# Relative-bias table: one packed load on the scalar queue, its matmuls moved to the kernel's start, its PSUM copy moved to the vector engine

A Trainium2 kernel in raw Bass, reviewed for correctness before it was run.

## The reference

~~~python
import math
import jax, jax.numpy as jnp
from jax import lax
import numpy as np
D_MODEL = 1024
BATCH = 1
SEQ = 256
DEPTH = 1
ATTN_HEADS = 8
ATTN_HEAD_DIM = D_MODEL // ATTN_HEADS
ATTN_WIDTH = ATTN_HEADS * ATTN_HEAD_DIM
MOBA_BLOCK = 256
MOBA_TOPK = 3
MOBA_Q_CHUNK = 32
REL_BUCKETS = 32
REL_MAX_DIST = 1024
SSM_INNER = 2 * D_MODEL
SSM_HEAD_DIM = 64
SSM_HEADS = SSM_INNER // SSM_HEAD_DIM
SSM_GROUPS = 4
SSM_HEADS_PER_GROUP = SSM_HEADS // SSM_GROUPS
SSM_STATE = 128
SSM_CONV = 4
SSM_CHUNK = 256
SSM_CONV_DIM = SSM_INNER + 2 * SSM_GROUPS * SSM_STATE
MEM_LEN = 256
MEM_HEADS = 4
MEM_HEAD_DIM = D_MODEL // MEM_HEADS
MEM_WIDTH = MEM_HEADS * MEM_HEAD_DIM
N_BRANCHES = 3
FFN_HIDDEN = ((8 * D_MODEL // 3 + 255) // 256) * 256
FFN_CONV = 3
NORM_EPS = 1e-6
IN_SIZES = (ATTN_WIDTH, ATTN_WIDTH, ATTN_WIDTH, SSM_INNER, SSM_CONV_DIM, SSM_HEADS, MEM_WIDTH, N_BRANCHES * D_MODEL)
IN_WIDTH = ATTN_WIDTH * 3 + SSM_INNER + SSM_CONV_DIM + SSM_HEADS + MEM_WIDTH + N_BRANCHES * D_MODEL
kernel_name = 'hybrid_moba_ssd_memory_gated_block'
def rms_norm(x, g):
    xf = x.astype(jnp.float32)
    y = xf * lax.rsqrt(jnp.mean(xf * xf, axis=-1, keepdims=True) + NORM_EPS)
    return (y * g.astype(jnp.float32)).astype(x.dtype)
def gated_group_rms_norm(y, z, g):
    v = y.astype(jnp.float32) * jax.nn.silu(z.astype(jnp.float32))
    shp = v.shape
    v = v.reshape(shp[:-1] + (SSM_GROUPS, shp[-1] // SSM_GROUPS))
    v = v * lax.rsqrt(jnp.mean(v * v, axis=-1, keepdims=True) + NORM_EPS)
    return (v.reshape(shp) * g.astype(jnp.float32)).astype(z.dtype)
def causal_dwconv(x, w, b):
    k_w, c = w.shape
    y = lax.conv_general_dilated(x, w[:, None, :].astype(x.dtype), window_strides=(1,),
                                 padding=[(k_w - 1, 0)], dimension_numbers=('NWC', 'WIO', 'NWC'),
                                 feature_group_count=c)
    return y + b.astype(x.dtype)
def t5_bucket(dist):
    n = jnp.maximum(dist, 0)
    max_exact = REL_BUCKETS // 2
    nf = jnp.maximum(n, max_exact).astype(jnp.float32)
    large = max_exact + (jnp.log(nf / max_exact) / math.log(REL_MAX_DIST / max_exact)
                         * (REL_BUCKETS - max_exact)).astype(jnp.int32)
    large = jnp.minimum(large, REL_BUCKETS - 1)
    return jnp.where(n < max_exact, n, large)
def moba_attention(q, k, v, rel_bias):
    bsz, s_len, n_h, d_h = q.shape
    nb = -(-s_len // MOBA_BLOCK)
    s_pad = nb * MOBA_BLOCK
    pad = s_pad - s_len
    q, k, v = [jnp.pad(t, ((0, 0), (0, pad), (0, 0), (0, 0))).transpose(0, 2, 1, 3) for t in (q, k, v)]
    kb = k.reshape(bsz, n_h, nb, MOBA_BLOCK, d_h)
    vb = v.reshape(bsz, n_h, nb, MOBA_BLOCK, d_h)
    k_mean = jnp.mean(kb.astype(jnp.float32), axis=3)
    q_blk = jnp.arange(s_pad) // MOBA_BLOCK
    gate = jnp.einsum('bhsd,bhnd->bhsn', q.astype(jnp.float32), k_mean)
    fully_past = jnp.arange(nb)[None, :] < q_blk[:, None]
    gate = jnp.where(fully_past, gate, -jnp.inf)
    topk = min(MOBA_TOPK, nb)
    _, sel = lax.top_k(gate, topk)
    scale = d_h ** -0.5
    bias_tab = rel_bias.T
    b_idx = jnp.arange(bsz)[:, None, None]
    h_idx = jnp.arange(n_h)[None, :, None]
    j = jnp.arange(MOBA_BLOCK)
    def one_chunk(ci):
        start = ci * MOBA_Q_CHUNK
        q_c = lax.dynamic_slice_in_dim(q, start, MOBA_Q_CHUNK, axis=2).astype(jnp.float32) * scale
        sel_c = lax.dynamic_slice_in_dim(sel, start, MOBA_Q_CHUNK, axis=2)
        qpos = start + jnp.arange(MOBA_Q_CHUNK)
        own = start // MOBA_BLOCK
        valid = jnp.arange(topk) < own
        sel_flat = sel_c.reshape(bsz, n_h, MOBA_Q_CHUNK * topk)
        k_sel = kb[b_idx, h_idx, sel_flat].reshape(bsz, n_h, MOBA_Q_CHUNK, topk, MOBA_BLOCK, d_h)
        v_sel = vb[b_idx, h_idx, sel_flat].reshape(bsz, n_h, MOBA_Q_CHUNK, topk, MOBA_BLOCK, d_h)
        k_own = lax.dynamic_index_in_dim(kb, own, axis=2, keepdims=False)
        v_own = lax.dynamic_index_in_dim(vb, own, axis=2, keepdims=False)
        dist_sel = qpos[:, None, None] - (sel_c[..., None] * MOBA_BLOCK + j)
        bias_sel = bias_tab[h_idx[..., None, None], t5_bucket(dist_sel)]
        s_sel = jnp.einsum('bhqd,bhqkjd->bhqkj', q_c, k_sel.astype(jnp.float32)) + bias_sel
        s_sel = jnp.where(valid[:, None], s_sel, -jnp.inf)
        dist_own = qpos[:, None] - (own * MOBA_BLOCK + j)[None, :]
        s_own = jnp.einsum('bhqd,bhjd->bhqj', q_c, k_own.astype(jnp.float32)) + bias_tab[:, t5_bucket(dist_own)]
        s_own = jnp.where(dist_own >= 0, s_own, -jnp.inf)
        s_all = jnp.concatenate([s_sel.reshape(bsz, n_h, MOBA_Q_CHUNK, topk * MOBA_BLOCK), s_own], axis=-1)
        p = jax.nn.softmax(s_all, axis=-1)
        p_sel = p[..., :topk * MOBA_BLOCK].reshape(bsz, n_h, MOBA_Q_CHUNK, topk, MOBA_BLOCK)
        p_own = p[..., topk * MOBA_BLOCK:]
        o = (jnp.einsum('bhqkj,bhqkjd->bhqd', p_sel, v_sel.astype(jnp.float32))
             + jnp.einsum('bhqj,bhjd->bhqd', p_own, v_own.astype(jnp.float32)))
        return o.astype(v.dtype)
    out = lax.map(one_chunk, jnp.arange(s_pad // MOBA_Q_CHUNK))
    out = out.transpose(1, 0, 3, 2, 4).reshape(bsz, s_pad, n_h * d_h)
    return out[:, :s_len]
def ssd_chunked_scan(xh, dt, a_neg, bm, cm, d_skip):
    bsz, s_len = xh.shape[:2]
    L = SSM_CHUNK
    nc = -(-s_len // L)
    pad = nc * L - s_len
    xf = xh.astype(jnp.float32)
    def chunks(t, tail):
        t = jnp.pad(t, [(0, 0), (0, pad)] + [(0, 0)] * (t.ndim - 2))
        return jnp.moveaxis(t.reshape((bsz, nc, L) + tail), 1, 0)
    x_c = chunks(xf * dt[..., None], (SSM_GROUPS, SSM_HEADS_PER_GROUP, SSM_HEAD_DIM))
    a_c = chunks(dt * a_neg, (SSM_GROUPS, SSM_HEADS_PER_GROUP))
    b_c = chunks(bm.astype(jnp.float32), (SSM_GROUPS, SSM_STATE))
    c_c = chunks(cm.astype(jnp.float32), (SSM_GROUPS, SSM_STATE))
    causal = jnp.tril(jnp.ones((L, L), dtype=bool))
    def step(state, inp):
        xc, ac, bc, cc = inp
        acs = jnp.cumsum(ac, axis=1)
        seg = acs[:, :, None] - acs[:, None, :]
        decay = jnp.exp(jnp.where(causal[None, :, :, None, None], seg, -jnp.inf))
        cb = jnp.einsum('blgn,bsgn->blsg', cc, bc)
        y_diag = jnp.einsum('blsg,blsgh,bsghp->blghp', cb, decay, xc)
        y_off = jnp.einsum('blgn,bghpn->blghp', cc, state) * jnp.exp(acs)[..., None]
        decay_end = jnp.exp(acs[:, -1:] - acs)
        new_state = (state * jnp.exp(acs[:, -1])[..., None, None]
                     + jnp.einsum('bsgn,bsgh,bsghp->bghpn', bc, decay_end, xc))
        return new_state, y_diag + y_off
    state0 = jnp.zeros((bsz, SSM_GROUPS, SSM_HEADS_PER_GROUP, SSM_HEAD_DIM, SSM_STATE), jnp.float32)
    _, ys = lax.scan(step, state0, (x_c, a_c, b_c, c_c))
    y = jnp.moveaxis(ys, 0, 1).reshape(bsz, nc * L, SSM_HEADS, SSM_HEAD_DIM)[:, :s_len]
    return y + d_skip.astype(jnp.float32)[:, None] * xf
def memory_cross_attention(qm, mem, mem_norm_g, w_mem_kv):
    bsz, s_len = qm.shape[:2]
    kv = rms_norm(mem, mem_norm_g) @ w_mem_kv
    km, vm = jnp.split(kv, 2, axis=-1)
    km = km.reshape(bsz, -1, MEM_HEADS, MEM_HEAD_DIM).astype(jnp.float32)
    vm = vm.reshape(bsz, -1, MEM_HEADS, MEM_HEAD_DIM).astype(jnp.float32)
    s = jnp.einsum('bshd,bmhd->bhsm', qm.astype(jnp.float32) * MEM_HEAD_DIM ** -0.5, km)
    p = jax.nn.softmax(s, axis=-1)
    o = jnp.einsum('bhsm,bmhd->bshd', p, vm)
    return o.reshape(bsz, s_len, MEM_WIDTH).astype(qm.dtype)
def hybrid_layer(h, mem, rel_bias, mix_norm_g, w_in, b_gate, ssm_conv_w, ssm_conv_b, ssm_dt_bias,
                 ssm_A_log, ssm_D, ssm_norm_g, mem_norm_g, w_mem_kv, w_br_attn, w_br_ssm, w_br_mem,
                 w_out, ffn_norm_g, w_ffn_up, ffn_conv_w, ffn_conv_b, w_ffn_down):
    bsz, s_len, _ = h.shape
    u = rms_norm(h, mix_norm_g)
    proj = u @ w_in
    split_points = []
    acc = 0
    for sz in IN_SIZES[:-1]:
        acc += sz
        split_points.append(acc)
    q, k, v, z, xbc, dt_raw, qm, gate_logits = jnp.split(proj, split_points, axis=-1)
    hs = (bsz, s_len, ATTN_HEADS, ATTN_HEAD_DIM)
    o_attn = moba_attention(q.reshape(hs), k.reshape(hs), v.reshape(hs), rel_bias)
    xbc = jax.nn.silu(causal_dwconv(xbc, ssm_conv_w, ssm_conv_b))
    xs, bm, cm = jnp.split(xbc, [SSM_INNER, SSM_INNER + SSM_GROUPS * SSM_STATE], axis=-1)
    dt = jax.nn.softplus(dt_raw.astype(jnp.float32) + ssm_dt_bias.astype(jnp.float32))
    a_neg = -jnp.exp(ssm_A_log.astype(jnp.float32))
    y = ssd_chunked_scan(xs.reshape(bsz, s_len, SSM_HEADS, SSM_HEAD_DIM), dt, a_neg,
                         bm.reshape(bsz, s_len, SSM_GROUPS, SSM_STATE),
                         cm.reshape(bsz, s_len, SSM_GROUPS, SSM_STATE), ssm_D)
    o_ssm = gated_group_rms_norm(y.reshape(bsz, s_len, SSM_INNER), z, ssm_norm_g)
    o_mem = memory_cross_attention(qm.reshape(bsz, s_len, MEM_HEADS, MEM_HEAD_DIM), mem, mem_norm_g, w_mem_kv)
    gates = jax.nn.sigmoid((gate_logits + b_gate).reshape(bsz, s_len, N_BRANCHES, D_MODEL))
    merged = (gates[:, :, 0] * (o_attn @ w_br_attn) + gates[:, :, 1] * (o_ssm @ w_br_ssm)
              + gates[:, :, 2] * (o_mem @ w_br_mem))
    h = h + merged @ w_out
    hid = causal_dwconv(rms_norm(h, ffn_norm_g) @ w_ffn_up, ffn_conv_w, ffn_conv_b)
    g_ff, up = jnp.split(hid, 2, axis=-1)
    return h + (jax.nn.silu(g_ff) * up) @ w_ffn_down
def setup_inputs(seed: int = 0) -> dict:
    key = jax.random.key(seed)
    ks = jax.random.split(key, 24)
    f32 = jnp.float32
    def nrm(k, shape, scale):
        return jax.random.normal(k, shape, f32) * scale
    L = DEPTH
    D = D_MODEL
    F2 = 2 * FFN_HIDDEN
    dt0 = jnp.exp(jax.random.uniform(ks[8], (L, SSM_HEADS), f32, math.log(1e-3), math.log(1e-1)))
    return {
        'x': nrm(ks[0], (BATCH, SEQ, D), 1.0),
        'mem': nrm(ks[1], (BATCH, MEM_LEN, D), 1.0),
        'rel_bias': nrm(ks[2], (REL_BUCKETS, ATTN_HEADS), 0.3),
        'mix_norm_g': 1.0 + nrm(ks[3], (L, D), 0.05),
        'w_in': nrm(ks[4], (L, D, IN_WIDTH), D ** -0.5),
        'b_gate': nrm(ks[5], (L, N_BRANCHES * D), 0.1),
        'ssm_conv_w': nrm(ks[6], (L, SSM_CONV, SSM_CONV_DIM), SSM_CONV ** -0.5),
        'ssm_conv_b': nrm(ks[7], (L, SSM_CONV_DIM), 0.02),
        'ssm_dt_bias': dt0 + jnp.log(-jnp.expm1(-dt0)),
        'ssm_A_log': jnp.log(jax.random.uniform(ks[9], (L, SSM_HEADS), f32, 1.0, 16.0)),
        'ssm_D': 1.0 + nrm(ks[10], (L, SSM_HEADS), 0.1),
        'ssm_norm_g': 1.0 + nrm(ks[11], (L, SSM_INNER), 0.05),
        'mem_norm_g': 1.0 + nrm(ks[12], (L, D), 0.05),
        'w_mem_kv': nrm(ks[13], (L, D, 2 * MEM_WIDTH), D ** -0.5),
        'w_br_attn': nrm(ks[14], (L, ATTN_WIDTH, D), ATTN_WIDTH ** -0.5),
        'w_br_ssm': nrm(ks[15], (L, SSM_INNER, D), SSM_INNER ** -0.5),
        'w_br_mem': nrm(ks[16], (L, MEM_WIDTH, D), MEM_WIDTH ** -0.5),
        'w_out': nrm(ks[17], (L, D, D), D ** -0.5),
        'ffn_norm_g': 1.0 + nrm(ks[18], (L, D), 0.05),
        'w_ffn_up': nrm(ks[19], (L, D, F2), D ** -0.5),
        'ffn_conv_w': nrm(ks[20], (L, FFN_CONV, F2), FFN_CONV ** -0.5),
        'ffn_conv_b': nrm(ks[21], (L, F2), 0.02),
        'w_ffn_down': nrm(ks[22], (L, FFN_HIDDEN, D), FFN_HIDDEN ** -0.5),
        'final_norm_g': 1.0 + nrm(ks[23], (D,), 0.05),
    }
def reference(x, mem, rel_bias, mix_norm_g, w_in, b_gate, ssm_conv_w, ssm_conv_b, ssm_dt_bias, ssm_A_log,
              ssm_D, ssm_norm_g, mem_norm_g, w_mem_kv, w_br_attn, w_br_ssm, w_br_mem, w_out, ffn_norm_g,
              w_ffn_up, ffn_conv_w, ffn_conv_b, w_ffn_down, final_norm_g):
    h = x
    for l in range(DEPTH):
        h = hybrid_layer(h, mem, rel_bias, mix_norm_g[l], w_in[l], b_gate[l], ssm_conv_w[l], ssm_conv_b[l],
                         ssm_dt_bias[l], ssm_A_log[l], ssm_D[l], ssm_norm_g[l], mem_norm_g[l], w_mem_kv[l],
                         w_br_attn[l], w_br_ssm[l], w_br_mem[l], w_out[l], ffn_norm_g[l], w_ffn_up[l],
                         ffn_conv_w[l], ffn_conv_b[l], w_ffn_down[l])
    return rms_norm(h, final_norm_g)
_drawn_inputs = setup_inputs
def setup_inputs(seed=0):
    import zlib
    import numpy as np
    out = dict(_drawn_inputs(seed))
    spreads = {}
    factors = {'b_gate': 2.681,
     'ssm_conv_b': 12.764,
     'mem_norm_g': 8.0,
     'ffn_conv_b': 11.756,
     'rel_bias': 7.014,
     'ssm_D': 4.634,
     'ssm_norm_g': 7.461,
     'ffn_norm_g': 4.865}
    for name, (base, spread) in spreads.items():
        noise = np.random.default_rng([zlib.crc32(name.encode()), seed]).standard_normal(out[name].shape)
        drawn = base * np.exp(spread * noise) if base else spread * noise
        out[name] = __import__('jax').numpy.asarray(drawn.astype(out[name].dtype))
    for name, factor in factors.items():
        out[name] = (out[name] * factor).astype(out[name].dtype)
    return out
~~~

## The kernel before

This version passed the check below.

Parts that the change does not touch are left out, as marked.

~~~python
import numpy as np
import concourse.bass as bass
from concourse import mybir
F32 = mybir.dt.float32
F32R = mybir.dt.float32r
ALU = mybir.AluOpType
ACT = mybir.ActivationFunctionType
AX = mybir.AxisListType.X
P = 128
KB = 1024
EPS = 1e-6
MASKED = -1e30
D = 1024
T = 256
NT = T // P
KT = D // P
HEADS, DH = 8, 128
BUCKETS, MAX_DIST = 32, 1024
SSM = 2 * D
SHD = 64
SHEADS = SSM // SHD
GROUPS, STATE = 4, 128
HPG = SHEADS // GROUPS
GC = SSM // GROUPS
GT = GC // P
TAPS = 4
CONV_T = (SSM + 2 * GROUPS * STATE) // P
MHEADS, MDH = 4, 256
FFN = 2816
FTAPS = 3
FT = FFN // P
F_STEPS = FFN // 256
QC, KC, VC = 0, D, 2 * D
ZC = 3 * D
XC = ZC + SSM
BC = XC + SSM
CC = BC + GROUPS * STATE
DTC = CC + GROUPS * STATE
QMC = DTC + SHEADS
GATEC = QMC + D
SLOTS = 3
Q = 32
CW = 256
CHUNK = KT * CW
RW = 2 * CW
HK = KT // 2
V_BANKS, G1_BANKS, OUT_BANKS, H_BANKS = (2, 5), (0, 7), ((2, 3), (6, 7)), (4, 5, 0, 3)
SUM_BANKS, GATE_BANKS = (0, 1), (6, 7)
Y_PARTS = ((0, 0, 512, 4), (0, 512, 512, 5), (1, 0, 512, 6), (1, 512, 256, 1), (1, 768, 256, 3))
Y_STAT = (6, 7, 8, 9, 0)
X_HALVES = ((4, 0), (5, 0), (6, 0), (7, 0), (1, 0), (2, 0), (3, 0), (4, T))
SSM_BANKS = SUM_BANKS, (2, 3)
LAG = 2 * P - 1
BIAS_W = 3 * P
RA, RB, RC, RD, RE, RF, RG = 0, 8, 12, 16, 20, 24, 26
RL = RG + F_STEPS - 2
MERGE = [(half, kind, kh) for half in range(2) for kind, n in (("ssm", 4), ("gate0", 2), ("attn", 2), ("gate2", 2),
                                                               ("mem", 2)) for kh in range(n)]
MIDDLE = len(MERGE) // 2 + 1
LAST = {"ssm": 3, "gate0": 1, "attn": 1, "gate2": 1, "mem": 1}
DT_STEPS = 15
ATANH = (0.6666666663487307, 0.4000001361856799, 0.2857015771328347, 0.22267825103576466, 0.1743618998736301, 0.20882213339364528)
def constants():
    p, c = np.arange(P)[:, None], np.arange(P)[None, :]
    upper = (c >= p).astype(np.float32)
    ones = np.ones((P, P), np.float32)
    square = np.concatenate([np.eye(P, dtype=np.float32), upper, ones, upper, ones], axis=1)
    dist = LAG - np.arange(BIAS_W)
    n = np.maximum(dist, 0)
    half = BUCKETS // 2
    far = np.maximum(n, half).astype(np.float32)
    large = half + (np.log(far / np.float32(half)) / np.float32(np.log(MAX_DIST / half))
                    * np.float32(BUCKETS - half)).astype(np.int32)
    bucket = np.where(n < half, n, np.minimum(large, BUCKETS - 1))
    table = np.zeros((BUCKETS + 1, BIAS_W), np.float32)
    table[:BUCKETS] = bucket[None, :] == np.arange(BUCKETS)[:, None]
    table[BUCKETS] = np.where(dist < 0, np.float32(MASKED), np.float32(0))
    return square, table, np.ones((1, HEADS), np.float32)
def build(nc, x, mem, rel_bias, w_in, b_gate, w_mem_kv, w_br_attn, w_br_ssm, w_br_mem, w_out, w_ffn_up, w_ffn_down,
          final_norm_g, square, table, one_row, mem_cols, mix_cols, columns, out):
    base = -(-nc.sbuf_base // 64) * 64
    def place(name, at, shape, dtype=F32):
        return nc.alloc_sbuf_tensor_at(name, [P, *shape], dtype, offset=base + int(at * KB))
    w_raw = place("w_raw", 0, [SLOTS, CHUNK])
    w_hi = place("w_hi", 24, [SLOTS, CHUNK], F32R)
    w_lo = place("w_lo", 48, [SLOTS, CHUNK], F32R)
    tok_hi = place("tok_hi", 72, [KT, T], F32R)
    tok_lo = place("tok_lo", 80, [KT, T], F32R)
    sq = place("square_c", 88, [5 * P])
    ident, tri_wide, ones = sq[:, 0:P], sq[:, P:3 * P], sq[:, 4 * P:5 * P]
    cb_mask = sq[:, P:4 * P]
    table_s = place("table_s", 90.5, [BIAS_W])
    relb = place("relb", 92, [HEADS])
    widths = ((TAPS + 1) * CONV_T, 2 * KT + SSM // P, SSM // P, 4 * 2 * FT, 2 * SHEADS)
    params = place("params", 95, [sum(widths)])
    ends = [sum(widths[:n + 1]) for n in range(len(widths))]
    cols_conv, cols_gate, cols_skip, cols_up, dt_rows = (params[:, e - w:e] for e, w in zip(ends, widths))
    cols_conv = cols_conv.rearrange("p (a c) -> p a c", a=TAPS + 1)
    cols_up = cols_up.rearrange("p (a c) -> p a c", a=4)
    dt_rows = dt_rows.rearrange("p (a h) -> p a h", a=2)
    stat = place("stat", 97.25, [NT * 5])
    pow_c = place("pow_c", 97.3125, [NT * GROUPS])
    zero_s = place("zero_s", 99.46875, [P // 2])
    group_rstd = place("group_rstd", 99.71875, [NT * GROUPS])
    soft = place("soft", 97.375, [4, 4])
    msoft = place("msoft", 97.4375, [4, NT])
    R = 100
    a_neg = place("a_neg", 97.5, [SHEADS])
# ... lines 109 to 138 left out
    acs_row = place("acs_row", R + 21.5, [P])
    bias_row = place("bias_row", R + 22.5, [P])
    acs_b = place("acs_b", R + 24, [SHEADS, T])
    decay = place("decay", R + 56, [HPG, 3 * P])
# ... lines 143 to 154 left out
    m_factor = place("m_factor", R + 36, [T])
    bias_t = place("bias_t", R + 24, [HEADS, 3 * P])
    mem_x = place("mem_x", R + 88, [KT, T])
    mem_nat = place("mem_nat", R + 36, [NT, D])
# ... lines 159 to 192 left out
    ps = nc.alloc_psum_tensor("ps", [P, 8, 512], F32)
    acs_d = nc.dram_tensor("acs_d", (SHEADS, T), F32, kind="Internal").ap()
    group_d = nc.dram_tensor("group_d", (GROUPS, T), F32, kind="Internal").ap()
    factor_d = nc.dram_tensor("factor_d", (GROUPS, T), F32, kind="Internal").ap()
    m_factor_d = nc.dram_tensor("m_factor_d", (T,), F32, kind="Internal").ap()
    bias_once = nc.dram_tensor("bias_once", (HEADS, BIAS_W), F32, kind="Internal").ap()
    bias_d = nc.dram_tensor("bias_d", (HEADS, P, BIAS_W), F32, kind="Internal").ap()
# ... lines 200 to 269 left out
    def split_hi(act, r, s, first=False):
        act.wait_ge(loaded[s], 32 * (r + 1) if s else 32 * r)
        if not first:
            act.wait_ge(gemm_done[s], r)
        act.activation(w_hi[:, s, :], w_raw[:, s, :], ACT.Copy).then_inc(hi_ready[s], 1)
    def split_lo(dve, r, s):
        dve.wait_ge(hi_ready[s], r + 1)
# ... lines 277 to 296 left out
    def three(pe, o, a, b, start, stop, **kw):
        pe.matmul(o, a[0], b[0], start=start, stop=False, **kw)
        pe.matmul(o, a[0], b[1], start=False, stop=False, **kw)
        return pe.matmul(o, a[1], b[0], start=False, stop=stop, **kw)
    def wide_part(pe, s, t, kh, bank, hi, lo, last=1):
        for k in range(HK):
            cut, w = slice(t * P, (t + 1) * P), slice(k * RW, (k + 1) * RW)
            mm = three(pe, ps[:, bank, :], (hi[:, kh * HK + k, cut], lo[:, kh * HK + k, cut]),
                       (w_hi[:, s, w], w_lo[:, s, w]), kh == 0 and k == 0, kh == last and k == HK - 1)
        return mm
    def gemm_wide(pe, r, kh, hi, lo):
        pe.wait_ge(lo_ready[2], r + 2)
# ... lines 309 to 313 left out
    def down_part(pe, s, t, hi, lo, first=False):
        for half in range(2):
            for k in range(2):
                cut, w = slice(t * P, (t + 1) * P), slice(k * D + half * 512, k * D + half * 512 + 512)
                mm = three(pe, ps[:, 4 + 2 * t + half, :], (hi[:, k, cut], lo[:, k, cut]),
                           (w_hi[:, s, w], w_lo[:, s, w]), first and k == 0, False, skip_group_check=True)
        return mm
    def down_end(pe, n):
        t, c0, width, bank = Y_PARTS[n]
        for k in range(2):
            cut, w = slice(t * P, (t + 1) * P), slice(k * D + c0, k * D + c0 + width)
            mm = three(pe, ps[:, bank, 0:width], (end_hi[:, k, cut], end_lo[:, k, cut]), (w_hi[:, 0, w], w_lo[:, 0, w]),
                       bank < 4 and k == 0, False, skip_group_check=True)
        return mm
    def open_bank(pe, b):
        z = zero_s[:].bitcast(mybir.dt.bfloat16)
        pe.matmul(ps[:, b, :].rearrange("p (a n) -> p a n", n=P), z, z.unsqueeze(1).to_broadcast([P, 4, P]),
                  start=True, stop=False, skip_group_check=True)
    def keep_warm(pe, n):
        z = zero_s[:].bitcast(mybir.dt.bfloat16)
        for _ in range(n):
            pe.matmul(ps[:, 3, :].rearrange("p (a n) -> p a n", n=P), z, z.unsqueeze(1).to_broadcast([P, 4, P]),
                      start=True, stop=True)
    def turn(pe, src, k, t, bank):
        o = (k % 2) * T + t * P
        return pe.transpose(ps[:, bank, o:o + P], src[:, t, k * P:(k + 1) * P], ident)
    def x_half(k):
        bank, at = X_HALVES[k]
        return ps[:, bank, at:at + T]
    def part_of(w, j):
        return w[:, 0, :].rearrange("p (k n) -> p k n", k=KT)[:, :, j * P:(j + 1) * P]
    def halfcols(n):
        return slice(n % 2 * (D // 2), (n % 2 + 1) * (D // 2))
    def attend_bank(n):
        return (7, 7, 2, 6)[n - 1]
    def halves(b):
        return ps[:, b, :].rearrange("p (a n) -> p a n", a=2)
    def on_all(v, n):
        return v.rearrange("(a d) -> a d", a=1).to_broadcast([P, n])
    def rows(v):
        return v.rearrange("(c p) -> c p", p=P)
    def conv_tile(s, j, g):
        return GROUPS * GT + GROUPS * j + g if s == 0 else GT * g + 2 * (s - 1) + j
    with nc.Block() as block:
        @block.sync
        def _(sp):
            wi = w_in[0]
            x_tiles = x[0].rearrange("(t p) d -> p t d", p=P)
            sp.dma_start(x_nat[:, 0, 0:D], x_tiles[:, 0, :]).then_inc(x_in[0], 16)
            sp.dma_start(x_nat[:, 1, 0:D], x_tiles[:, 1, :]).then_inc(x_in[1], 16)
            sp.dma_start(cols_mix[:], mix_cols).then_inc(gain_in, 16)
            sp.dma_start(sq[:, 0:P], square[:, 0:P]).then_inc(const_in, 16)
            first_b, first_c = (wi[:, col:col + STATE].rearrange("(k p) n -> p k n", p=P) for col in (BC, CC))
            slot = w_raw[:, 0, :].rearrange("p (k n) -> p k n", k=KT)
            for n, ks in enumerate((slice(0, KT // 2), slice(KT // 2, KT))):
                sp.dma_start(slot[:, ks, 0:P], first_b[:, ks, :]).then_inc(first_in[n], 16)
            for n, ks in enumerate((slice(0, KT // 2), slice(KT // 2, KT))):
                sp.dma_start(slot[:, ks, P:CW], first_c[:, ks, :]).then_inc(second_in[n], 16)
            sp.dma_start(wdt_raw[:], wi[:, DTC:DTC + SHEADS].rearrange("(k p) n -> p k n", p=P)).then_inc(dtw_in, 16)
            load(sp, 0, 1, wi, XC)
            sp.dma_start(params[:], columns).then_inc(params_in, 16)
            load(sp, 0, 2, wi, XC + CW)
            sp.dma_start(sq[:, P:5 * P], square[:, P:5 * P]).then_inc(masks_in, 16)
            sp.dma_start(table_s[0:BUCKETS + 1, :], table).then_inc(relb_in, 16)
            sp.dma_start(relb[0:BUCKETS, :], rel_bias).then_inc(relb_in, 16)
            sp.dma_start(relb[BUCKETS:BUCKETS + 1, :], one_row).then_inc(relb_in, 16)
            load(sp, 1, 0, wi, ZC)
            load(sp, 1, 1, wi, ZC + CW)
            load(sp, 1, 2, wi, QMC)
            sp.wait_ge(bias_copied, 1)
            for b in range(3):
                sp.dma_start(bias_once[:, b * P:(b + 1) * P], bias_row[b * Q:b * Q + HEADS, :]).then_inc(bias_kept, 16)
            load_bc(sp, 2, 1)
            load(sp, 2, 1, wi, XC + GC)
            load(sp, 2, 2, wi, XC + CW + GC)
            load(sp, 3, 0, wi, ZC + GC)
            load(sp, 3, 1, wi, ZC + CW + GC)
            load(sp, 3, 2, wi, QMC + CW)
            sp.wait_ge(bias_kept, 16 * 3)
            with sp.Fori(2, GROUPS) as g:
                r = 2 * g
# ... lines 395 to 400 left out
                four = bass.ds(4 * (g - 2), 4)
                sp.dma_start(bias_d[four], bias_once[four].unsqueeze(1).to_broadcast([4, P, BIAS_W])).then_inc(
                    bias_out, 16)
            load(sp, RB, 0, wi, KC)
# ... lines 405 to 407 left out
            for c0, at, n in ((0, LAG, P), (P, LAG - P, T)):
                src = bass.AP(tensor=bias_d.tensor, offset=at, ap=[[BIAS_W - 1, P], [P * BIAS_W, HEADS], [1, n]])
                sp.dma_start(bias_t[:, :, c0:c0 + n], src).then_inc(bias_in, 16)
            sp.dma_start(mem_nat[:], mem[0].rearrange("(p t) d -> p t d", p=P)).then_inc(m_in, 16)
            load_wide(sp, RB, 2, wi, (VC, 0))
            for i in range(1, 4):
# ... lines 414 to 416 left out
                if i == 1:
                    sp.wait_ge(v_ready, GROUPS)
                    sp.dma_start(mem_x[:], mem_cols.rearrange("(k p) t -> p k t", p=P)).then_inc(mx_in, 16)
            for i in range(4):
                load_wide(sp, RC + i, 0, wi, (GATEC + D + RW * (i // 2), i % 2))
                load(sp, RC + i, 1, w_mem_kv[0], CW * i)
                load_wide(sp, RC + i, 2, w_mem_kv[0], (D + RW * (i // 2), i % 2))
                if i in (1, 2):
                    sp.wait_ge(qm_low, i)
                    sp.dma_start(bias_g1[i - 1][:], on_all(b_gate[0, D + RW * (i - 1):D + RW * i], RW)).then_inc(
                        (bias_in, bias_g1_in)[i - 1], 16)
            merge_w = {"ssm": (w_br_ssm[0], 0), "gate0": (wi, GATEC), "attn": (w_br_attn[0], 0),
                       "gate2": (wi, GATEC + 2 * D), "mem": (w_br_mem[0], 0)}
            for n in range(len(MERGE)):
                half, kind, kh = MERGE[n]
                w, col = merge_w[kind]
                load_wide(sp, RD + n // SLOTS, n % SLOTS, w, (col + RW * half, kh))
                if n == 2:
                    sp.wait_ge(qm_low, 4)
                    sp.wait_ge(bank_free[0], RD + 1)
                    for j in range(2):
                        sp.dma_start(bias_g02[j][:], on_all(b_gate[0, 2 * D * j:2 * D * j + D], D)).then_inc(
                            bias_in, 16)
                if n == 11:
                    sp.wait_ge(os_lo_s, GROUPS)
                    sp.wait_ge(om_lo_s, 4)
                    sp.dma_start(h_nat[:], x_tiles).then_inc(x_in[0], 16)
            load_wide(sp, RF, 0, w_out[0], (0, 0))
            load_wide(sp, RF, 1, w_out[0], (RW, 0))
            load_wide(sp, RF, 2, w_out[0], (0, 1))
            sp.wait_ge(gemm_done[0], RD + 6)
            sp.dma_start(gain_fin[:], on_all(final_norm_g, D)).then_inc(gain_in, 16)
            load_wide(sp, RF + 1, 0, w_out[0], (RW, 1))
            load(sp, RF + 1, 1, w_ffn_up[0], 0)
            load(sp, RF + 1, 2, w_ffn_up[0], FFN)
            with sp.Fori(1, F_STEPS - 2) as f:
                r = f + (RG - 1)
                load(sp, r, 0, w_ffn_up[0], CW * f)
                load(sp, r, 1, w_ffn_up[0], FFN + CW * f)
                load_down(sp, r, 2, f - 1)
            load(sp, RL - 1, 0, w_ffn_up[0], CW * (F_STEPS - 2))
            load(sp, RL - 1, 1, w_ffn_up[0], FFN + CW * (F_STEPS - 2))
            load(sp, RL - 1, 2, w_ffn_up[0], CW * (F_STEPS - 1))
            load(sp, RL, 0, w_ffn_up[0], FFN + CW * (F_STEPS - 1))
            load_down(sp, RL, 1, F_STEPS - 3)
            load_down(sp, RL, 2, F_STEPS - 2)
            load_down(sp, RL + 1, 0, F_STEPS - 1)
            sp.wait_ge(y_first, 1)
            sp.dma_start(out[0, 0:P, :], h_sc[:, 0, :]).then_inc(y_out, 16)
            sp.wait_ge(y_right, 1)
            sp.dma_start(out[0, P:T, halfcols(1)], h_sc[:, 1, halfcols(1)]).then_inc(y_out, 16)
            sp.wait_ge(y_out, 16 * 3)
        @block.tensor
        def _(pe):
            pe.wait_ge(zeros_set, 1)
            keep_warm(pe, 14)
            open_bank(pe, 0)
            pe.wait_ge(const_in, 16)
            pe.wait_ge(x_in[0], 16)
            pe.wait_ge(x_in[1], 16)
            def turn_scaled(t, ks):
                pe.wait_ge(diag_set, t + 1)
                for k in ks:
                    mm = pe.matmul(x_half(k)[:, t * P:(t + 1) * P], x_nat[:, t, k * P:(k + 1) * P], diag[:, t, :],
                                   start=True, stop=True)
                    if t:
                        mm.then_inc(x_turned, 1)
            def first_part(n, j, ks, tiles=None):
                pe.wait_ge(first_lo, n)
                return cols_part(pe, 0, j, ks, ps[:, 0, j * T:(j + 1) * T], tok_hi, tok_lo, start=False, stop=False,
                                 tiles=tiles, skip_group_check=True)
            turn_scaled(0, range(5))
            turn_scaled(1, range(4))
# ... lines 490 to 498 left out
            first_part(4, 1, range(KT // 2, KT)).then_inc(gemm_done[0], 1)
            pe.wait_ge(wdt_rest, 1)
            pe.wait_ge(wdt_lo_s, 1)
            for k in range(KT):
                pe.matmul(ps[:, 4, 0:T], wdt_both[:, k, :], tok_hi[:, k, :], start=k == 0, stop=False)
                mm = pe.matmul(ps[:, 4, 0:T], wdt_both[:, k, :], tok_lo[:, k, :], start=False, stop=k == KT - 1)
            mm.then_inc(dt_mm, 1)
            def turn_dt():
                pe.wait_ge(fold_set, 1)
                pe.wait_ge(dt_copied, 1)
                for t in range(NT):
                    mm = pe.matmul(ps[:, 6, t * SHEADS:(t + 1) * SHEADS], dt_raw[0:2 * SHEADS, t * P:(t + 1) * P],
                                   fold[0:2 * SHEADS, :], start=True, stop=True)
                mm.then_inc(dt_turned, 1)
            gemm_cols(pe, 0, 1, tok_hi, tok_lo, between=turn_dt)
            pe.wait_ge(relb_in, 48)
            for b in range(3):
                mm = pe.matmul(ps[b * Q:b * Q + HEADS, 5, 0:P], relb[0:BUCKETS + 1, :],
                               table_s[0:BUCKETS + 1, b * P:(b + 1) * P], start=True, stop=True)
            mm.then_inc(bias_mm, 1)
            gemm_cols(pe, 0, 2, tok_hi, tok_lo)
            def decay_sums():
                pe.wait_ge(masks_in, 16)
                pe.wait_ge(dt_step, DT_STEPS)
                pe.matmul(ps[:, 7, 0:SHEADS], tri_wide[:, 0:P], da_s[:, 0, :], start=True, stop=True)
                pe.matmul(ps[:, 7, SHEADS:2 * SHEADS], tri_wide[:, P:2 * P], da_s[:, 0, :], start=True, stop=False)
                pe.matmul(ps[:, 7, SHEADS:2 * SHEADS], tri_wide[:, 0:P], da_s[:, 1, :], start=False, stop=True)
                row = ps[0:2 * SHEADS, 7, T:T + P]
                pe.matmul(row[0:SHEADS], da_s[:, 0, :], tri_wide[:, 0:P], start=True, stop=True)
                pe.matmul(row[SHEADS:2 * SHEADS], da_s[:, 0, :], tri_wide[:, P:2 * P], start=True, stop=False)
                pe.matmul(row[SHEADS:2 * SHEADS], da_s[:, 1, :], tri_wide[:, 0:P], start=False,
                          stop=True).then_inc(acs_mm, 1)
            def rest_of_group(g, between=None):
                r = 2 * g + 1
                gemm_cols(pe, r, 0, tok_hi, tok_lo, between=between)
# ... lines 534 to 765 left out
            with pe.Fori(2, F_STEPS - 2) as f:
                ffn_step(f)
            gemm_cols(pe, RL - 1, 0, tok_hi, tok_lo)
            gemm_cols(pe, RL - 1, 1, tok_hi, tok_lo)
            pe.wait_ge(bank_free[2], RF + 3)
            gemm_cols(pe, RL - 1, 2, tok_hi, tok_lo, free=())
            gemm_cols(pe, RL, 0, tok_hi, tok_lo)
            down(RL, 1, F_STEPS - 2, hid_hi, hid_lo)
            down(RL, 2, F_STEPS - 1, last_hi, last_lo)
            pe.wait_ge(hid_lo_s, F_STEPS)
            pe.wait_ge(lo_ready[0], RL + 3)
            for n in range(len(Y_PARTS)):
                down_end(pe, n).then_inc(down_done, 1)
        @block.scalar
        def _(act):
            act.wait_ge(small_set, 2)
            act.activation(junk_x[:, 0, 0:NT * GROUPS], pow_c[:], ACT.Square).then_inc(squares_warm, 1)
            act.wait_ge(squares_warm, 1)
            for t in range(NT):
                act.wait_ge(x_in[t], 16)
                act.activation(junk_x[:, t, :], x_nat[:, t, 0:D + 1], ACT.Square, scale=D ** -0.5,
                               accum_out=stat[:, t:t + 1]).then_inc(x_sumsq, 1)
            halves_k = slice(0, KT // 2), slice(KT // 2, KT)
            def first_split(j, n, done):
                act.wait_ge((second_in if j else first_in)[n], 16)
                act.activation(part_of(w_hi, j)[:, halves_k[n]], part_of(w_raw, j)[:, halves_k[n]],
                               ACT.Copy).then_inc(done, 1)
            def tokens_hi(ks):
                for k in ks:
                    act.wait_ge(x_turned, k + 1)
                    act.activation(tok_hi[:, k, :], x_half(k), ACT.Copy, scale=cols_mix[:, k:k + 1]).then_inc(x_hi, 1)
            first_split(0, 0, first_hi)
            first_split(0, 1, first_hi)
# ... lines 799 to 803 left out
            act.wait_ge(dtw_in, 16)
            act.activation(wdt_both[:, :, 0:SHEADS], wdt_raw[:], ACT.Copy).then_inc(wdt_hi_s, 1)
            split_hi(act, 0, 1, first=True)
            split_hi(act, 0, 2, first=True)
            act.wait_ge(params_in, 16)
            act.activation(a_neg[:], dt_rows[:, 1, :], ACT.Exp).then_inc(a_exp, 1)
            act.wait_ge(dt_mm, 1)
            act.activation(dt_raw[0:2 * SHEADS, :], ps[0:2 * SHEADS, 4, 0:T], ACT.Copy).then_inc(dt_copied, 1)
            def load_acs(g):
                act.dma_start(acs_b[:, bass.ds(HPG * g, HPG), :], acs_d[bass.ds(HPG * g, HPG), :].rearrange(
                    "(a h) t -> a h t", a=1).to_broadcast([P, HPG, T])).then_inc(acs_in, 16)
            def group(g, first=False, last=False):
                r = 2 * g
                for s in range(SLOTS):
                    act.wait_ge(gemm_done[s], r + 1)
                    if first and s == 0:
                        act.wait_ge(params_ready, 2)
                    for j in range(2):
                        c = conv_tile(s, j, g)
                        act.activation(conv_a[:, s, j, :], ps[:, s, j * T:(j + 1) * T], ACT.Identity,
                                       bias=cols_conv[:, TAPS, bass.ds(c, 1)],
                                       scale=cols_conv[:, TAPS - 1, bass.ds(c, 1)])
                    act.activation(pad_x[:, s, :, TAPS - 1:], halves(s), ACT.Copy).then_inc(bank_free[s], 1)
                    if first and s == 0:
                        act.wait_ge(dt_step, 2)
                        act.activation(dt_w[2][:], dt_w[1][:], ACT.Exp).then_inc(dt_exp, 1)
                    split_hi(act, r + 1, s)
                    if first and s == 1:
                        act.wait_ge(bias_mm, 1)
                        act.activation(bias_row[0:2 * Q + HEADS, :], ps[0:2 * Q + HEADS, 5, 0:P],
                                       ACT.Copy).then_inc(bias_copied, 1)
                    if first and s == 2:
                        act.wait_ge(acs_mm, 1)
                        act.activation(acs_s[:].rearrange("p t h -> p (t h)"), ps[:, 7, 0:NT * SHEADS],
                                       ACT.Copy).then_inc(acs_ready, 1)
                        act.activation(acs_row[0:2 * SHEADS, :], ps[0:2 * SHEADS, 7, T:T + P],
                                       ACT.Copy).then_inc(acs_ready, 1)
                        act.wait_ge(acs_ready, 2)
                        for t in range(NT):
                            act.dma_start(acs_d[:, t * P:(t + 1) * P],
                                          acs_row[t * SHEADS:(t + 1) * SHEADS, :]).then_inc(acs_out, 16)
                    act.wait_ge(conv_step, 18 * g + 6 * s + 6)
                    act.activation(tanh_a[:, s], conv_a[:, s], ACT.Tanh).then_inc(conv_tanh, 1)
                if not first:
                    exponents(g, 0, range(0, HPG // 2))
                    if not last:
# ... lines 850 to 868 left out
                act.wait_ge(gemm_done[2], r + 2)
                act.activation(qm[:, bass.ds(2 * g, 2), :], halves(2), ACT.Copy).then_inc(bank_free[2], 1)
                split_hi(act, r + 2, 2)
                act.wait_ge(seg_ready, 2 * g + 2)
                act.activation(decay[:], decay[:], ACT.Exp, scale=-1.0).then_inc(decay_ready, 1)
            def exponents(g, t, heads):
                act.wait_ge(acs_in, 16 * g + 16)
                if heads[0] == 0 and t == 0:
                    act.wait_ge(y_mm, g)
                c, first = ((slice(0, T), 0), (slice(T, T + P), P))[t]
# ... lines 879 to 892 left out
            def attended_hi(n):
                act.wait_ge(o_mm, n)
                act.activation(oa_hi[:, 2 * n - 2:2 * n, :], halves(attend_bank(n)), ACT.Copy).then_inc(oa_hi_s, 1)
            def heads(i, first=False):
                r = RB + i
# ... lines 898 to 900 left out
                if not first:
                    act.wait_ge(p_turned, 2 * i - 1)
                    act.activation(prob_t[:, 0, :], ps[:, 3, 0:3 * P], ACT.Copy).then_inc(pt_ready, 1)
                act.wait_ge(gemm_done[1], r + 1)
                act.activation(q_t[:], halves(1), ACT.Copy, scale=DH ** -0.5).then_inc(bank_free[1], 1)
                split_hi(act, r + 1, 1)
                if first:
# ... lines 908 to 911 left out
                if i % 2:
                    act.wait_ge(gemm_done[2], r + 1)
                    for t in range(NT):
                        act.activation(v_t[:, t, :], ps[:, V_BANKS[t], :], ACT.Copy).then_inc(bank_free[2], 1)
                split_hi(act, r + 1, 2)
                act.wait_ge(s_neg, i + 1)
# ... lines 918 to 926 left out
            def mem_high(j):
                act.wait_ge(m_scaled, j + 1)
                act.activation(me_hi[:, 2 * j:2 * j + 2, :], mem_x[:, 2 * j:2 * j + 2, :], ACT.Copy).then_inc(m_hi, 1)
            squares(GROUPS)
            act.wait_ge(m_factor_kept, 16)
# ... lines 932 to 948 left out
            def mem_attended_hi(n):
                act.wait_ge(mo_mm, n)
                act.activation(om_hi[:, 2 * n - 2:2 * n, :], halves(6), ACT.Copy).then_inc(om_hi_s, 1)
            def mem_head(i, first=False):
                r = RC + i
                act.wait_ge(bank_free[2], RB + 1)
                if not first:
                    act.wait_ge(ms_mm, i)
                act.activation(qm_hi[:], qm[:, 2 * i:2 * i + 2, :], ACT.Copy).then_inc(qm_hi_s, 1)
                if first:
                    attended_hi(3)
                    act.wait_ge(p_turned, 7)
                    act.activation(prob_t[:, 0, :], ps[:, 3, 0:3 * P], ACT.Copy).then_inc(pt_ready, 1)
                    act.wait_ge(p_turned, 8)
                    act.wait_ge(group_kept, 48)
                    act.dma_start(rstd_g[:], factor_d.unsqueeze(0).to_broadcast([P, GROUPS, T])).then_inc(rstd_g_in, 16)
                else:
                    if i > 1:
                        mem_attended_hi(i - 1)
                    act.wait_ge(mp_turned, i)
                    act.activation(mprob_hi[:], halves(4), ACT.Copy).then_inc(mpt_hi_s, 1)
                split_hi(act, r + 1, 0)
                act.wait_ge(gemm_done[1], r + 1)
                act.activation(km_hi[:], halves(1), ACT.Copy).then_inc(km_hi_s, 1)
                split_hi(act, r + 1, 1)
                if i % 2:
# ... lines 975 to 979 left out
                act.wait_ge(norm_step, GT * i + GT)
                act.activation(os_hi[:, bass.ds(GT * i, GT), :], o_tmp[:], ACT.Copy).then_inc(os_hi_s, 1)
                if i % 2:
                    act.wait_ge(gemm_done[2], r + 1)
                    for t in range(NT):
                        act.activation(vm_hi[:, t, :], ps[:, V_BANKS[t], :], ACT.Copy).then_inc(vm_hi_s, 1)
                act.wait_ge(ms_neg, i + 1)
                for t in range(NT):
# ... lines 988 to 995 left out
            def merged_hi(half):
                for b in range(2):
                    act.wait_ge(late_turned, 2 * half + b + 1)
                    k = HK * half + 2 * b
                    act.activation(mg_hi[:, k:k + 2, :], halves(4 + b), ACT.Copy, scale=0.5).then_inc(mg_hi_s, 1)
            merge_split_hi(0)
            mem_attended_hi(3)
            act.wait_ge(mp_turned, 4)
            act.activation(mprob_hi[:], halves(4), ACT.Copy).then_inc(mpt_hi_s, 1)
            merge_split_hi(1)
            mem_attended_hi(4)
            for n in range(2, len(MERGE)):
                merge_split_hi(n)
                half, kind, kh = MERGE[n]
                if kind in ("gate0", "gate2") and kh:
                    act.wait_ge(gates_out, 4 * half + (4 if kind == "gate2" else 2))
                    act.activation(gate_t[:], gate_t[:], ACT.Tanh, scale=0.5).then_inc(gate_tanh_s, 1)
# ... lines 1013 to 1015 left out
            def h_high(c):
                act.wait_ge(late_turned, c + 5)
                for j in range(2):
                    k = 2 * c + j
                    act.activation(tok_hi[:, k, :], ps[:, H_BANKS[c], j * T:(j + 1) * T], ACT.Copy,
                                   scale=cols_gate[:, 2 * KT + k:2 * KT + k + 1]).then_inc(h_hi, 1)
            split_hi(act, RF + 1, 0)
# ... lines 1023 to 1030 left out
            def ffn(f, sa, na, sb, nb, after_gate, after_up, last, first=False, hi=hid_hi):
# ... lines 1032 to 1046 left out
                act.wait_ge(hid_done, f + 1)
                if not first and hi is hid_hi:
                    act.wait_ge(gemm_done[2], f + RG)
                act.activation(hi[:], hid[:], ACT.Copy).then_inc(hid_hi_s, 1)
                for rr, ss in last:
                    split_hi(act, rr, ss)
# ... lines 1053 to 1063 left out
            act.wait_ge(y_gained, 3)
            act.wait_ge(y_rstd, 2)
            act.activation(h_sc[:, 1, halfcols(0)], h_sc[:, 1, halfcols(0)], ACT.Copy,
                           scale=stat[:, 0:1]).then_inc(y_left, 1)
            act.wait_ge(y_left, 1)
            act.dma_start(out[0, P:T, halfcols(0)], h_sc[:, 1, halfcols(0)]).then_inc(y_out, 16)
        @block.vector
        def _(dve):
            dve.memset(zero_s[:], 0.0).then_inc(zeros_set, 1)
            for s in range(SLOTS):
                dve.memset(pad_x[:, s, 0, 0:TAPS - 1], 0.0).then_inc(lo_ready[s], 1)
                dve.memset(pad_x[:, s, 1, 0:TAPS - 1], 0.0).then_inc(bank_free[s], 1)
            dve.memset(pow_c[:], -0.5).then_inc(small_set, 1)
            dve.memset(x_nat[:, :, D:D + 1], (D * EPS) ** 0.5).then_inc(small_set, 1)
            dve.memset(wdt_both[:, :, 2 * SHEADS:P].bitcast(F32), 0.0).then_inc(wdt_rest, 1)
            dve.wait_ge(const_in, 16)
            for t in range(NT):
                dve.wait_ge(x_rstd, t + 1)
                dve.tensor_scalar(diag[:, t, :], ident, stat[:, t:t + 1], None, ALU.mult).then_inc(diag_set, 1)
            def first_split_lo(j, n, done):
                ks = slice(n * KT // 2, (n + 1) * KT // 2)
                dve.tensor_tensor(part_of(w_lo, j)[:, ks], part_of(w_raw, j)[:, ks],
                                  part_of(w_hi, j)[:, ks].bitcast(F32), ALU.subtract).then_inc(done, 1)
            def tokens_lo(ks):
                for k in ks:
                    dve.wait_ge(x_hi, k + 1)
                    dve.scalar_tensor_tensor(tok_lo[:, k, :], x_half(k), cols_mix[:, k:k + 1],
                                             tok_hi[:, k, :].bitcast(F32), ALU.mult, ALU.subtract).then_inc(x_lo, 1)
            dve.wait_ge(first_hi, 1)
            first_split_lo(0, 0, first_lo)
            dve.wait_ge(gain_in, 16)
# ... lines 1095 to 1526 left out
            mean_so_far(1, 0)
            y_factor(1)
            mean_so_far(2)
            mean_so_far(3, 2)
            mean_so_far(4, 3)
            y_factor(4)
_INS = ("x", "mem", "rel_bias", "w_in", "b_gate", "w_mem_kv", "w_br_attn", "w_br_ssm", "w_br_mem", "w_out",
        "w_ffn_up", "w_ffn_down", "final_norm_g")
def columns_of(*vectors):
    return np.ascontiguousarray(np.concatenate([np.reshape(v, (-1, P)) for v in vectors]).T)
def kernel(**inputs):
    import concourse.bacc as bacc
    from concourse.bass_utils import run_bass_kernel_spmd
    nc = bacc.Bacc("TRN2", target_bir_lowering=False, num_devices=1, dynamic_dma_scratch_size=1024)
    arrays = {n: np.ascontiguousarray(inputs[n]) for n in _INS}
    arrays |= dict(zip(("square_table", "bucket_table", "one_row"), constants()))
    arrays["mem_cols"] = np.ascontiguousarray(inputs["mem"][0].T)
    arrays["mix_cols"] = columns_of(inputs["mix_norm_g"][0])
    per_row = [np.broadcast_to(inputs[n][0], (P, SHEADS)) for n in ("ssm_dt_bias", "ssm_A_log")]
    arrays["columns"] = np.concatenate(
        [columns_of(inputs["ssm_conv_w"][0], inputs["ssm_conv_b"][0], inputs["ssm_norm_g"][0], inputs["ffn_norm_g"][0],
                    inputs["mem_norm_g"][0], np.repeat(inputs["ssm_D"][0], SHD), inputs["ffn_conv_w"][0],
                    inputs["ffn_conv_b"][0]), *per_row], axis=1)
    aps = [nc.dram_tensor(n, a.shape, mybir.dt.from_np(a.dtype), kind="ExternalInput").ap() for n, a in arrays.items()]
    out = nc.dram_tensor("out", (1, T, D), F32, kind="ExternalOutput").ap()
    build(nc, *aps, out)
    r = run_bass_kernel_spmd(nc, [arrays], core_ids=[0])
    return r.results[0]["out"]
~~~

## The change

The bucket table, the relative bias and the row of ones are joined on the host into one `bias_cols` array. A single DMA on the scalar queue, issued at the very start, replaces three small ones on the sync queue. The three bias matmuls then run during the PE warm-up, in place of one dummy matmul, so the gap between two projection GEMMs disappears. The copy to `bias_row` moves to the vector engine, which is idle then, and shortens the scalar engine's work in the first group.

~~~diff
--- before.py
+++ after.py
@@ -74,11 +74,11 @@
     bucket = np.where(n < half, n, np.minimum(large, BUCKETS - 1))
     table = np.zeros((BUCKETS + 1, BIAS_W), np.float32)
     table[:BUCKETS] = bucket[None, :] == np.arange(BUCKETS)[:, None]
     table[BUCKETS] = np.where(dist < 0, np.float32(MASKED), np.float32(0))
-    return square, table, np.ones((1, HEADS), np.float32)
-def build(nc, x, mem, rel_bias, w_in, b_gate, w_mem_kv, w_br_attn, w_br_ssm, w_br_mem, w_out, w_ffn_up, w_ffn_down,
-          final_norm_g, square, table, one_row, mem_cols, mix_cols, columns, out):
+    return square, table
+def build(nc, x, mem, w_in, b_gate, w_mem_kv, w_br_attn, w_br_ssm, w_br_mem, w_out, w_ffn_up, w_ffn_down,
+          final_norm_g, square, bias_cols, mem_cols, mix_cols, columns, out):
     base = -(-nc.sbuf_base // 64) * 64
     def place(name, at, shape, dtype=F32):
         return nc.alloc_sbuf_tensor_at(name, [P, *shape], dtype, offset=base + int(at * KB))
     w_raw = place("w_raw", 0, [SLOTS, CHUNK])
@@ -88,10 +88,10 @@
     tok_lo = place("tok_lo", 80, [KT, T], F32R)
     sq = place("square_c", 88, [5 * P])
     ident, tri_wide, ones = sq[:, 0:P], sq[:, P:3 * P], sq[:, 4 * P:5 * P]
     cb_mask = sq[:, P:4 * P]
-    table_s = place("table_s", 90.5, [BIAS_W])
-    relb = place("relb", 92, [HEADS])
+    bias_s = place("bias_s", 90.5, [BIAS_W + HEADS])
+    table_s, relb = bias_s[:, 0:BIAS_W], bias_s[:, BIAS_W:]
     widths = ((TAPS + 1) * CONV_T, 2 * KT + SSM // P, SSM // P, 4 * 2 * FT, 2 * SHEADS)
     params = place("params", 95, [sum(widths)])
     ends = [sum(widths[:n + 1]) for n in range(len(widths))]
     cols_conv, cols_gate, cols_skip, cols_up, dt_rows = (params[:, e - w:e] for e, w in zip(ends, widths))
@@ -373,11 +373,8 @@
             load(sp, 0, 1, wi, XC)
             sp.dma_start(params[:], columns).then_inc(params_in, 16)
             load(sp, 0, 2, wi, XC + CW)
             sp.dma_start(sq[:, P:5 * P], square[:, P:5 * P]).then_inc(masks_in, 16)
-            sp.dma_start(table_s[0:BUCKETS + 1, :], table).then_inc(relb_in, 16)
-            sp.dma_start(relb[0:BUCKETS, :], rel_bias).then_inc(relb_in, 16)
-            sp.dma_start(relb[BUCKETS:BUCKETS + 1, :], one_row).then_inc(relb_in, 16)
             load(sp, 1, 0, wi, ZC)
             load(sp, 1, 1, wi, ZC + CW)
             load(sp, 1, 2, wi, QMC)
             sp.wait_ge(bias_copied, 1)
@@ -468,10 +465,17 @@
             sp.wait_ge(y_out, 16 * 3)
         @block.tensor
         def _(pe):
             pe.wait_ge(zeros_set, 1)
-            keep_warm(pe, 14)
+            keep_warm(pe, 5)
+            pe.wait_ge(relb_in, 16)
+            for b in range(3):
+                mm = pe.matmul(ps[b * Q:b * Q + HEADS, 5, 0:P], relb[0:BUCKETS + 1, :],
+                               table_s[0:BUCKETS + 1, b * P:(b + 1) * P], start=True, stop=True)
+            mm.then_inc(bias_mm, 1)
+            keep_warm(pe, 8)
             open_bank(pe, 0)
+            pe.wait_ge(bias_copied, 1)
             pe.wait_ge(const_in, 16)
             pe.wait_ge(x_in[0], 16)
             pe.wait_ge(x_in[1], 16)
             def turn_scaled(t, ks):
@@ -510,13 +514,8 @@
                     mm = pe.matmul(ps[:, 6, t * SHEADS:(t + 1) * SHEADS], dt_raw[0:2 * SHEADS, t * P:(t + 1) * P],
                                    fold[0:2 * SHEADS, :], start=True, stop=True)
                 mm.then_inc(dt_turned, 1)
             gemm_cols(pe, 0, 1, tok_hi, tok_lo, between=turn_dt)
-            pe.wait_ge(relb_in, 48)
-            for b in range(3):
-                mm = pe.matmul(ps[b * Q:b * Q + HEADS, 5, 0:P], relb[0:BUCKETS + 1, :],
-                               table_s[0:BUCKETS + 1, b * P:(b + 1) * P], start=True, stop=True)
-            mm.then_inc(bias_mm, 1)
             gemm_cols(pe, 0, 2, tok_hi, tok_lo)
             def decay_sums():
                 pe.wait_ge(masks_in, 16)
                 pe.wait_ge(dt_step, DT_STEPS)
@@ -777,8 +776,9 @@
             for n in range(len(Y_PARTS)):
                 down_end(pe, n).then_inc(down_done, 1)
         @block.scalar
         def _(act):
+            act.dma_start(bias_s[0:BUCKETS + 1, :], bias_cols).then_inc(relb_in, 16)
             act.wait_ge(small_set, 2)
             act.activation(junk_x[:, 0, 0:NT * GROUPS], pow_c[:], ACT.Square).then_inc(squares_warm, 1)
             act.wait_ge(squares_warm, 1)
             for t in range(NT):
@@ -827,12 +827,8 @@
                     if first and s == 0:
                         act.wait_ge(dt_step, 2)
                         act.activation(dt_w[2][:], dt_w[1][:], ACT.Exp).then_inc(dt_exp, 1)
                     split_hi(act, r + 1, s)
-                    if first and s == 1:
-                        act.wait_ge(bias_mm, 1)
-                        act.activation(bias_row[0:2 * Q + HEADS, :], ps[0:2 * Q + HEADS, 5, 0:P],
-                                       ACT.Copy).then_inc(bias_copied, 1)
                     if first and s == 2:
                         act.wait_ge(acs_mm, 1)
                         act.activation(acs_s[:].rearrange("p t h -> p (t h)"), ps[:, 7, 0:NT * SHEADS],
                                        ACT.Copy).then_inc(acs_ready, 1)
@@ -1075,8 +1071,10 @@
                 dve.memset(pad_x[:, s, 1, 0:TAPS - 1], 0.0).then_inc(bank_free[s], 1)
             dve.memset(pow_c[:], -0.5).then_inc(small_set, 1)
             dve.memset(x_nat[:, :, D:D + 1], (D * EPS) ** 0.5).then_inc(small_set, 1)
             dve.memset(wdt_both[:, :, 2 * SHEADS:P].bitcast(F32), 0.0).then_inc(wdt_rest, 1)
+            dve.wait_ge(bias_mm, 1)
+            dve.tensor_copy(bias_row[0:2 * Q + HEADS, :], ps[0:2 * Q + HEADS, 5, 0:P]).then_inc(bias_copied, 1)
             dve.wait_ge(const_in, 16)
             for t in range(NT):
                 dve.wait_ge(x_rstd, t + 1)
                 dve.tensor_scalar(diag[:, t, :], ident, stat[:, t:t + 1], None, ALU.mult).then_inc(diag_set, 1)
@@ -1538,9 +1536,11 @@
     import concourse.bacc as bacc
     from concourse.bass_utils import run_bass_kernel_spmd
     nc = bacc.Bacc("TRN2", target_bir_lowering=False, num_devices=1, dynamic_dma_scratch_size=1024)
     arrays = {n: np.ascontiguousarray(inputs[n]) for n in _INS}
-    arrays |= dict(zip(("square_table", "bucket_table", "one_row"), constants()))
+    arrays["square_table"], table = constants()
+    rel_rows = np.concatenate([arrays.pop("rel_bias"), np.ones((1, HEADS), np.float32)])
+    arrays["bias_cols"] = np.concatenate([table, rel_rows], axis=1)
     arrays["mem_cols"] = np.ascontiguousarray(inputs["mem"][0].T)
     arrays["mix_cols"] = columns_of(inputs["mix_norm_g"][0])
     per_row = [np.broadcast_to(inputs[n][0], (P, SHEADS)) for n in ("ssm_dt_bias", "ssm_A_log")]
     arrays["columns"] = np.concatenate(
~~~

## The check

The check is the build for the chip, then a run in the instruction-level simulator with its race detector on. The run must end, and the outputs must be finite and agree with the reference within bounds. The ways it can end:

A. it passes
B. a data race: two accesses to the same memory (SBUF, PSUM or DRAM) that nothing orders, a PSUM bank conflict among them
C. a semaphore race: a wait that different increments can meet, or an increment or clear that is not ordered with a wait and can change what the wait sees
D. deadlock or hang: instructions wait on each other for ever, whether the build finds the cycle, the simulator stops, or the run times out
E. NaN or inf turns up in an output or on the way
F. wrong values: finite, but they differ from the reference by more than the check allows
G. a read of memory that was never written or still holds another tile's data, or an access out of bounds
H. the build refuses the kernel: no space, an operand or instruction that the hardware rules do not allow, or a check of the builder such as low-precision accumulation
I. the chip stops the program with an error

## The review, before the run

**Host side and arguments.** `table` is [33, 384] and `rel_rows` is [33, 8], so `bias_cols` is [33, 392] fp32. That matches `bias_s[0:BUCKETS + 1, :]`. Popping `rel_bias` and adding `square_table` then `bias_cols` keeps the dict in the order of the new `build` signature. Safe.

**SBUF placement.** `bias_s` takes 392·4 = 1568 bytes at 90.5 KB and ends at 92.03 KB, which is where `relb` ended before. The old table DMAs had no explicit wait of their own in front of them, so an earlier load adds no visible overlap hazard. Safe.

**Semaphores.**
- `relb_in` now gets one increment of 16, and PE waits for 16. Safe.
- `bias_mm` gets 1 from PE, and DVE waits for 1.
- `bias_copied` gets 1 from DVE; sync and PE both wait for 1.

**Deadlock.** PE needs `zeros_set`, which is DVE's first instruction, and the scalar DMA, which nothing precedes. DVE's new wait comes after all its start-up memsets. PE reaches `bias_mm` without anything DVE issues later. No cycle.

**Bank 5 ordering.** PE writes bank 5 and DVE reads it after `bias_mm`. The next PE write there is `x_half(1)`, since `X_HALVES[1]` is (5, 0), and it stands behind `pe.wait_ge(bias_copied, 1)`. Meanwhile `keep_warm(pe, 8)` writes bank 3 and `open_bank(pe, 0)` writes bank 0. No collision and no write over an unread result.

**Bank 5 contents.** The three matmuls write `ps[b * Q:b * Q + HEADS, 5, 0:P]`, that is partitions 0–7, 32–39 and 64–71. The copy reads `ps[0:2 * Q + HEADS, 5, 0:P]`, partitions 0–71. So 72 rows are read and 24 were written by those matmuls. Partitions 8–31 and 40–63, 48 rows of 128 columns, come from whatever was in the bank before.

In the old version the same span was harmless. The copy ran in the first group, after the token transposes had filled `ps[:, 5, 0:256]` on all 128 partitions through `x_half(1)`, so the gap rows held finite stale values.

In the new version the bias matmuls come before `turn_scaled`. The only earlier PE work is `keep_warm(pe, 5)`, and it writes bank 3. Nothing has touched bank 5, so the gap rows have never been written. The Trainium skill's PSUM page says a matmul marks written-bits per 32-partition quadrant while the data of the inactive partitions stays untouched. The bits therefore give these rows no value.

The simulator's fill makes them NaN, and `dve.tensor_copy(bias_row[0:2 * Q + HEADS, :], ...)` consumes them. The sync queue later stores only `bias_row[b * Q:b * Q + HEADS, :]`, so the final output would not carry the NaN. The illegal read still happens at the copy itself. Three eight-row copies, or a zeroing of bank 5 first, would avoid it.

**`bias_row` written earlier.** It sits at R + 22.5 and is now written before the x tiles are transposed. The placement of `x_nat`, `diag` and the dt buffers is not shown, so an overlap with a start-up buffer cannot be excluded. This is a lesser doubt.

**Lost ordering on ACT.** Dropping its `bias_mm` wait removes little. `gemm_done[1]` already covers the GEMM before the old bias matmuls, and `gemm_done[2]` is waited for next.

**Numerics.** The matmul operands and values are unchanged, and the copy is fp32 to fp32.

**Least trust:** the 72-row DVE copy from bank 5. The remaining question is whether the stop is reported as an uninitialised read or as a NaN.

Chances: A 0.18, B 0.07, C 0.02, D 0.02, E 0.26, F 0.02, G 0.41, H 0.02, I 0.00.

Forecast: G.

## The result

The version read memory that it had not written, or went out of bounds.

~~~text
RuntimeError: Attempt to read data for psum tensor ps (id: 1) accessed memory that's partially uninitialized
~~~

## The repair

A later version passed the same check. Against the failing version:

~~~diff
--- before.py
+++ after.py
@@ -323,22 +323,22 @@
         for k in range(2):
             cut, w = slice(t * P, (t + 1) * P), slice(k * D + c0, k * D + c0 + width)
             mm = three(pe, ps[:, bank, 0:width], (end_hi[:, k, cut], end_lo[:, k, cut]), (w_hi[:, 0, w], w_lo[:, 0, w]),
                        bank < 4 and k == 0, False, skip_group_check=True)
         return mm
     def open_bank(pe, b):
         z = zero_s[:].bitcast(mybir.dt.bfloat16)
         pe.matmul(ps[:, b, :].rearrange("p (a n) -> p a n", n=P), z, z.unsqueeze(1).to_broadcast([P, 4, P]),
                   start=True, stop=False, skip_group_check=True)
-    def keep_warm(pe, n):
+    def keep_warm(pe, n, bank=3):
         z = zero_s[:].bitcast(mybir.dt.bfloat16)
         for _ in range(n):
-            pe.matmul(ps[:, 3, :].rearrange("p (a n) -> p a n", n=P), z, z.unsqueeze(1).to_broadcast([P, 4, P]),
+            pe.matmul(ps[:, bank, :].rearrange("p (a n) -> p a n", n=P), z, z.unsqueeze(1).to_broadcast([P, 4, P]),
                       start=True, stop=True)
     def turn(pe, src, k, t, bank):
         o = (k % 2) * T + t * P
         return pe.transpose(ps[:, bank, o:o + P], src[:, t, k * P:(k + 1) * P], ident)
     def x_half(k):
         bank, at = X_HALVES[k]
         return ps[:, bank, at:at + T]
     def part_of(w, j):
         return w[:, 0, :].rearrange("p (k n) -> p k n", k=KT)[:, :, j * P:(j + 1) * P]
@@ -460,19 +460,19 @@
             load_down(sp, RL + 1, 0, F_STEPS - 1)
             sp.wait_ge(y_first, 1)
             sp.dma_start(out[0, 0:P, :], h_sc[:, 0, :]).then_inc(y_out, 16)
             sp.wait_ge(y_right, 1)
             sp.dma_start(out[0, P:T, halfcols(1)], h_sc[:, 1, halfcols(1)]).then_inc(y_out, 16)
             sp.wait_ge(y_out, 16 * 3)
         @block.tensor
         def _(pe):
             pe.wait_ge(zeros_set, 1)
-            keep_warm(pe, 5)
+            keep_warm(pe, 5, bank=5)
             pe.wait_ge(relb_in, 16)
             for b in range(3):
                 mm = pe.matmul(ps[b * Q:b * Q + HEADS, 5, 0:P], relb[0:BUCKETS + 1, :],
                                table_s[0:BUCKETS + 1, b * P:(b + 1) * P], start=True, stop=True)
             mm.then_inc(bias_mm, 1)
             keep_warm(pe, 8)
             open_bank(pe, 0)
             pe.wait_ge(bias_copied, 1)
             pe.wait_ge(const_in, 16)
~~~

## Which parts matter

Each of these was run through the same check:

- only the part of the repair at lines 332 to 335 (from `def keep_warm(pe, n):`) of the failing version: read memory that it had not written, or went out of bounds, as before

## Why

The fault is the span of the new vector copy, `dve.tensor_copy(bias_row[0:2 * Q + HEADS, :], ps[0:2 * Q + HEADS, 5, 0:P])`, together with its new place in time. With Q = 32 and HEADS = 8 it reads partitions 0–71 of bank 5, columns 0–127.

In the code shown, the only writes to those columns ahead of it are the three bias matmuls into `ps[b * Q:b * Q + HEADS, 5, 0:P]`. They fill partitions 0–7, 32–39 and 64–71. That is 24 rows of 72; partitions 8–31 and 40–63, 48 rows, are left.

On the tensor engine, the code before those matmuls is `pe.wait_ge(zeros_set, 1)`, `keep_warm(pe, 5)` and `pe.wait_ge(relb_in, 16)`. `keep_warm` wrote `ps[:, 3, :]`, so bank 5 was still untouched. The first write to all its partitions, through `x_half(1)` with `X_HALVES[1]` equal to (5, 0), comes behind `pe.wait_ge(bias_copied, 1)`, which the copy itself raises. The copy therefore always ran before that write. The tool's "partially uninitialized" read of `ps` fits a read with 24 written rows and 48 unwritten ones.

The earlier version copied the same 72 rows, but in the first group. By then `turn_scaled` had filled columns 0–255 of bank 5 on all 128 partitions, so the gap rows held old, finite data. Moving the matmuls to the kernel's start removed an initialisation that the wide copy had relied on without any line saying so.

The repair's effective line is `keep_warm(pe, 5, bank=5)`. Each such matmul has a 128-column stationary operand of zeros and a 4 × 128-column output, so it writes zeros over all 128 partitions and 512 columns of bank 5. The same engine then issues the bias matmuls, which overwrite the 24 useful rows. The gap rows hold zeros when the copy reads them.

The new parameter, `def keep_warm(pe, n, bank=3)` and `ps[:, bank, :]`, only makes that call possible. Applied alone it leaves both calls on bank 3, and its run failed as before. The call without the parameter was not run; Python would refuse the unknown keyword. The unchanged `keep_warm(pe, 8)` stays on bank 3 and plays no part.

This cures the read: the bytes are now written, in program order, before `bias_mm` releases the copy. The copy still carries 48 rows that the visible code never uses. Three copies of eight rows each would be another cure, not run.

The message names the tensor but neither the instruction nor the rows. Those come from reading the code, and from a repair that alters only which bank the first warm-up matmuls write. Whether the bias values were right in the failing version is not shown.

## On a chip

Probably no harm to the result: the copy would move stale PSUM bytes into the gap rows of `bias_row`, and the visible store takes only `bias_row[b * Q:b * Q + HEADS, :]`. The Trainium skill's page "PSUM — Partial Sum Buffer" says that PSUM keeps what the previous kernel left and reads as zero in a fresh process, and it mentions no error for such a read. This rests on that page and the code; a use of the gap rows in the lines left out is not excluded, and nothing was run on a chip.

## The review in hindsight

The review was right in cause and letter. The deciding step was to set the rows written against the rows read, "So 72 rows are read and 24 were written by those matmuls", and then to ask what had filled the rest in each version. It found `x_half(1)` for the old order and only bank 3 for the new one. One of its two suggested cures, zeroing bank 5 first, is what the repair does.

One sentence is terse but right: "The bits therefore give these rows no value." By the rule quoted just before it, a matmul sets the written-bits for the whole quadrant, inactive partitions included. The bits thus say nothing about whether the data was written; the fact that decides is that the data of those partitions stays untouched. 

## What to carry to other kernels

When an instruction is moved earlier, list everything that wrote its source before the move, not only its named producer. A read that spans gaps between several small outputs depends on whoever filled the gaps. Count partitions written against partitions read at the new place. If the gaps are to be read, write them first, with both the producer and the reader ordered behind that write; here a warm-up matmul of zeros aimed at that bank did so, since it was issued earlier on the tensor engine, whose matmuls complete in program order.
